# A change to a kernel

A Trainium2 kernel in raw Bass. Each change is traced through the code before it is run; then its result is given, and at the end why.

## The inputs

From the reference program:

~~~python
D_MODEL = 2048
BATCH = 1
SEQ = 256
DEPTH = 1
D_MIX = D_MODEL
D_POOL = D_MIX // 2
POOL_WINDOWS = (2, 4, 8, 16)
N_POOL_GROUPS = len(POOL_WINDOWS)
POOL_GROUP = D_POOL // N_POOL_GROUPS
D_ATTN = D_MIX - D_POOL
HEAD_DIM = 128
N_HEADS = D_ATTN // HEAD_DIM
IDX_HEADS = 16
IDX_DIM = 64
TOPK_MAX = 256
Q_BLOCK = 128
D_FF = 5632
CONV_WIDTH = 3
EPS = 1e-6
D_IN = D_POOL + 3 * D_ATTN + IDX_HEADS * IDX_DIM + IDX_DIM + IDX_HEADS
MOBA_HEADS = 8
MOBA_HEAD_DIM = 128
MOBA_WIDTH = MOBA_HEADS * MOBA_HEAD_DIM
MOBA_BLOCK = 256
MOBA_TOPK = 3
MOBA_Q_CHUNK = 64
PARTIAL_ROPE_DIM = MOBA_HEAD_DIM // 4
MLA_HEADS = 8
MLA_NOPE_DIM = 128
MLA_ROPE_DIM = 64
MLA_V_DIM = 128
MLA_Q_RANK = 512
MLA_KV_RANK = 256
MLA_WIDTH = MLA_HEADS * MLA_V_DIM
MLA_Q_BLOCK = 128
ROPE_THETA = 500000.0
D_FF_2 = -(-8 * D_MODEL // (3 * 256)) * 256
N_BRANCHES = 2
IN_SIZES = (MOBA_WIDTH, MOBA_WIDTH, MOBA_WIDTH, MLA_Q_RANK, MLA_KV_RANK, MLA_ROPE_DIM, N_BRANCHES * D_MODEL)
def setup_inputs(seed=0):
    out = dict(first_inputs(seed))
    for name, value in second_inputs(seed + 1).items():
        if name != "x":
            out[name + "_2"] = value
    return out
def setup_inputs(seed=0):
    import zlib
    import numpy as np
    out = dict(_drawn_inputs(seed))
    spreads = {}
    factors = {'pool_scale': 4.567,
     'q_norm_g': 8.0,
     'k_norm_g': 8.0,
     'ffn_norm_g': 3.956,
     'conv_b': 7.842,
     'attn_norm_2': 8.0,
     'q_norm_2': 8.0,
     'kv_norm_2': 8.0,
     'ffn_norm_2': 4.745,
     'final_norm_2': 2.813}
    for name, (base, spread) in spreads.items():
        noise = np.random.default_rng([zlib.crc32(name.encode()), seed]).standard_normal(out[name].shape)
        drawn = base * np.exp(spread * noise) if base else spread * noise
        out[name] = jnp.asarray(drawn.astype(out[name].dtype))
    for name, factor in factors.items():
        out[name] = (out[name] * factor).astype(out[name].dtype)
    return out
~~~

## The kernel

This version passes the check below. Parts that the changes do not touch are left out, as marked.

~~~python
import concourse.bass as bass
from concourse import mybir
from contextlib import ExitStack
import math
import numpy as np
F32 = mybir.dt.float32
F32R = mybir.dt.float32r
I32 = mybir.dt.int32
ALU = mybir.AluOpType
ACT = mybir.ActivationFunctionType
AX = mybir.AxisListType
P = 128
S = 256
NT = S // P
D = 2048
KT = D // P
CW = 512
KC = 2
KC_KW = 8
RING = 4
LEAD = 3
DFF = 5632
FT = DFF // P
# ... lines 24 to 27 left out
IDX_HEADS, IDX_DIM = 16, 64
KW = IDX_DIM + IDX_HEADS
# ... lines 30 to 38 left out
XT_PIECES = ((0, 1), (1, 2), (2, 4), (4, 8), (8, 12), (12, KT))
# ... lines 40 to 45 left out
def plan():
    groups, first, at, units = [], [], {}, []
    def group(*g):
        first.append(first[-1] + len(groups[-1][3]) if groups else 0)
        groups.append(g)
        return first[-1] + len(g[3])
    def put(n, *step):
        at.setdefault(n, []).append(step)
    whole = list(range(KT // KC))
    def copy_out(n, kind, *dest):
        g, lead = len(groups) - 1, 1
        put(n, "evac", kind, g, *dest)
        if kind != "stage":
# ... lines 59 to 67 left out
        if (name, half) == ("k1", 1):
            put(n + 4, "turn_copy", name, g)
            put(n + 5, "copy2", *dest)
# ... lines 71 to 77 left out
        if name in ("k1", "ka"):
            put(n + lead + (6 if name == "k1" else 8), "copy_k", u, g)
    def attend(a, which, pair):
        put(a, "scores", which, pair)
        put(a + 1, "mask", which)
        put(a + 2, "exp", which)
# ... lines 84 to 88 left out
    def residual(n, g, b, gain, quarters=None):
# ... lines 90 to 96 left out
            put(b + (7 if n < 3 else 3), "split_x", n, gain)
        else:
            put(b + 3, "times_gain", n)
        if n == 3:
            put(b + 5, "rstd")
    for n in range(4):
        put(8 + n, "square0", n)
    put(12, "rstd0")
    for n in range(2):
# ... lines 106 to 113 stand in the diff
    for half in range(2):
        for name, col in (("q1", 1024), ("k1", 2048), ("v1", 3072)):
            b = group("w_in", col + CW * half, CW, whole, "x")
            copy_out(b, "v" if name == "v1" else "stage", name, half)
            if name == "q1" and half == 0:
                for r, n in enumerate(range(12, 20)):
                    put(b + n, "topk", r)
                put(b + 20, "select")
            if name == "v1":
                attend(b + 4 - 6 * half, "one", 2 * half); attend(b + 12 - 6 * half, "one", 2 * half + 1)
    for n in range(2):
        b = group("w_in", CW * n, CW, whole, "x")
        put(b, "evac", "stage", len(groups) - 1)
        put(b + 1, "pool_d", n, len(groups) - 1); put(b + 2, "copy_d", n)
        put(b + 3, "pool_y", n); put(b + 4, "split_pool", n)
    for n in range(4):
        b = group("w_out", CW * n, CW, [0, 1, 4, 5, 6, 7, 2, 3] if n == 0 else whole, "y")
        residual(n, len(groups) - 1, b, G_FFN1, 0)
# ... lines 132 to 136 left out
    for n in range(4):
        b = group("w_down", CW * n, CW, list(range(FT // KC)), "f")
        residual(n, len(groups) - 1, b, G_ATTN2, 1)
    b = group("w_in_2", 3072, 512, whole, "x")
    put(b, "evac", "stage", len(groups) - 1); put(b + 1, "lat_square", "cq", len(groups) - 1)
    put(b + 1, "lat_blocks", "cq", len(groups) - 1)
# ... lines 143 to 146 left out
    put(b, "evac", "ckv", len(groups) - 1); put(b + 1, "lat_square", "ckv", len(groups) - 1)
    put(b + 1, "lat_blocks", "ckv", len(groups) - 1)
    for part in range(4):
        put(b + 2 + part, "move_lat", "ckv", part)
    put(b + 13, "split_lat", "ckv"); put(b + 2, "lat_rstd", "ckv"); put(b + 1, "rope", "kr", len(groups) - 1)
    put(b + 4, "turn_kr"); put(b + 5, "copy_kr")
    for name, col in (("qa", 0), ("ka", 1024), ("va", 2048)):
        b = group("w_in_2", col, CW, whole, "x")
        copy_out(b, "va" if name == "va" else "stage", name, 0)
    attend(b + 7, "moba", 0); attend(b + 15, "moba", 1)
    for n in range(3):
        b = group("w_uq_2", n, CW, [0, 1], "cq")
        copy_out(b, "stage", "qr" if n == 2 else "qn", n)
    for name, col in (("qa", 0), ("ka", 1024), ("va", 2048)):
        b = group("w_in_2", col + CW, CW, whole, "x")
        copy_out(b, "va" if name == "va" else "stage", name, 1)
    gates = [(0, 0), (1, 0), (0, 1), (1, 1), (0, 2), (1, 2), (0, 3), (1, 3)]
    for k, (ab, n) in enumerate(gates):
        if k < 4:
            b = group("w_ukv_2", CW * k, CW, [0], "ckv")
            put(b, "evac", "ukv", len(groups) - 1, k); put(b + 1, "turn_kn", k, len(groups) - 1)
# ... lines 168 to 172 left out
        put(b, "evac", "gate", len(groups) - 1, ab, n)
    for n in range(4):
        b = group("w_branch_a_2", CW * n, CW, [0, 1, 2, 3], "ya")
        put(b, "sigmoid", n); put(b, "mix_a", n, len(groups) - 1)
        b = group("w_branch_b_2", CW * n, CW, [0, 1, 2, 3], "yb")
        put(b, "mix_b", n, len(groups) - 1)
# ... lines 179 to 183 left out
    for n in range(4):
        b = group("w_out_2", CW * n, CW, whole, "m")
        residual(n, len(groups) - 1, b, G_FFN2, 2)
# ... lines 187 to 190 left out
    for n in range(4):
        b = group("w_down_2", CW * n, CW, list(range(FT // KC)), "f")
        if n < 3:
            residual(n, len(groups) - 1, b, None)
    return groups, first, at, units, up1, up2, b
# ... lines 196 to 205 left out
def two_layer_kernel(nc, a, out):
    groups, first, at, units, up1, up2, n_end = plan()
# ... lines 208 to 212 left out
    with ctx:
        def sb(name, shape, dt=F32, c=ctx):
            return c.enter_context(nc.sbuf_tensor(name, shape, dt))
        def sem(name):
            return ctx.enter_context(nc.semaphore(name))
# ... lines 218 to 220 left out
        xT_hi, xT_lo = xT[:, :, 0], xT[:, :, 1]
        w_raw = sb("w_raw", [P, RING, KC, CW])
        w_hi, w_lo = sb("w_hi", [P, RING, KC, CW], F32R), sb("w_lo", [P, RING, KC, CW], F32R)
        stage = sb("stage", [P, 2, NT, CW])
# ... lines 225 to 231 left out
        sumsq, meansq, rstd = sb("sumsq", [P, NT, 4]), sb("meansq", [P, NT]), sb("rstd", [P, NT])
# ... lines 233 to 240 left out
        with ExitStack() as r:
            with ExitStack() as s:
                x_in = sb("x_in", [P, KT, S], F32, s)
            with ExitStack() as s:
                over_y = [sb(f"over_y{k}", [P, 2 * CW], F32, s) for k in range(8)]
            y_hi, y_lo = sb("y_hi", [P, KT, S], F32R, r), sb("y_lo", [P, KT, S], F32R, r)
            with ExitStack() as q:
# ... lines 248 to 253 left out
                kdup = sb("kdup", [P, NT, P], F32, q)
                widx = sb("widx", [P, NT, IDX_HEADS], F32, q)
# ... lines 256 to 292 left out
        rel = half_a.rearrange("p a b -> p (a b)")
        last = stage[:].rearrange("p g t c -> p g (t c)")
        spare = w_raw[:].rearrange("p r k n -> p r (k n)")
        fgain = halves[:].rearrange("p s a b -> p (s a b)")
        acc = [[ctx.enter_context(nc.psum_tensor(f"acc{g}{t}", [P, CW], F32)) for t in range(NT)] for g in range(2)]
        T = [ctx.enter_context(nc.psum_tensor(f"bank{b}", [P, CW], F32)) for b in range(2)]
        pair_banks = ctx.enter_context(nc.psum_tensor("pair_banks", [P, 2, CW], F32))
        T += [pair_banks[:, 0], pair_banks[:, 1]]
        w_loaded = [sem(f"w_loaded{i}") for i in range(RING)]
        w_split_hi, w_split_lo, w_used = sem("w_split_hi"), sem("w_split_lo"), sem("w_used")
        acc_taken = [sem("acc_taken0"), sem("acc_taken1")]
        x_in_loaded = [sem(f"x_in_loaded{n}") for n in range(len(XT_PIECES))]
        x_loaded = [sem(f"x_loaded{n}") for n in range(4)]
        x_first_hi, x_hi_ready, x_lo_ready = sem("x_first_hi"), sem("x_hi_ready"), sem("x_lo_ready")
        w_half_loaded = [sem(f"w_half_loaded{c}") for c in range(2)]
        w_half_hi, w_half_lo = sem("w_half_hi"), sem("w_half_lo")
# ... lines 309 to 315 stand in the diff
        split_full, split_hi, split_lo = sem("split_full"), sem("split_hi"), sem("split_lo")
        copy_full, copy_done = sem("copy_full"), sem("copy_done")
        heads_mean, heads_rstd, heads_scaled, roped = sem("heads_mean"), sem("heads_rstd"), sem("heads_scaled"), sem("roped")
        rel_full, rel_done, isc_added = sem("rel_full"), sem("rel_done"), sem("isc_added")
        scores_full, scores_masked, exp_done = sem("scores_full"), sem("scores_masked"), sem("exp_done")
        lat_mean, lat_rstd = sem("lat_mean"), sem("lat_rstd")
        gates_open = sem("gates_open")
        up_moved = [sem("gate_moved"), sem("value_moved")]
        conv_seeded, conv_done, silu_done = sem("conv_seeded"), sem("conv_done"), sem("silu_done")
        hidden, hidden_hi, f_ready = sem("hidden"), sem("hidden_hi"), sem("f_ready")
        blocks_turned, blocks_moved = sem("blocks_turned"), sem("blocks_moved")
        unit_blocks, unit_moved, k_copied = sem("unit_blocks"), [sem(f"unit_moved{k}") for k in range(4)], sem("k_copied")
        p_blocks, p_moved = sem("p_blocks"), sem("p_moved")
        lat_blocks, lat_high, lat_low = sem("lat_blocks"), sem("lat_high"), sem("lat_low")
        lat_moved = [sem("cq_moved"), sem("ckv_moved")]
        mix_blocks, mix_moved = sem("mix_blocks"), sem("mix_moved")
        mix_high, mix_low = sem("mix_high"), sem("mix_low")
        x_blocks, x_high, x_low = sem("x_blocks"), sem("x_high"), sem("x_low")
        x_moved = sem("x_moved")
        dve_step, pool_step, normalised = sem("dve_step"), sem("pool_step"), sem("normalised")
        normalised_act = sem("normalised_act")
        first_tile_done, last_added, last_squared, last_rstd, before_ready, root_ready = (sem(n) for n in (
            "first_tile_done", "last_added", "last_squared", "last_rstd", "before_ready", "root_ready"))
        flat_stage = [stage[:, k].rearrange("p t c -> p (t c)") for k in range(2)]
# ... lines 340 to 569 left out
        def _(pool):
# ... lines 571 to 574 left out
            def power(n):
                pool.wait_ge(mean_ready, n + 1)
                pool.tensor_tensor(rstd[:], meansq[:], minus_half[:, 0:NT], ALU.pow).then_inc(rstd_ready, 1)
# ... lines 578 to 591 left out
            def on_rope(kind, g):
                pool.wait_ge(acc_taken[g % 2], 2 * (g // 2 + 1))
                pool.wait_ge(tables, 2)
                for t in range(NT):
# ... lines 596 to 611 left out
                    step(pool.tensor_tensor(tmp[0], x1, cs, ALU.mult))
                    step(pool.tensor_tensor(tmp[1], x2, sn, ALU.mult))
                    step(pool.tensor_tensor(tmp[2], x2, cs, ALU.mult))
                    step(pool.tensor_tensor(tmp[3], x1, sn, ALU.mult))
# ... lines 616 to 628 left out
            mine = {"headsq": on_heads, "rstd": on_rstd, "rstd0": on_rstd, "lat_rstd": on_lat, "rope": on_rope}
            for n in range(n_end + 8):
                for step_, *args in at.get(n, []):
                    if step_ in mine:
                        mine[step_](*args)
# ... lines 634 to 640 left out
        def _(pe):
# ... lines 642 to 644 left out
            free = {}
            def wait_bank(*banks):
                for b in banks:
                    if b in free:
                        pe.wait_ge(*free[b])
            def turn(bank, pos, src, part=P):
                if not turned_any:
                    pe.wait_ge(ident_loaded, 16)
                    turned_any.append(True)
                return pe.transpose(T[bank][:, pos:pos + part], src, ident[0:part, 0:part])
            def columns(c, k, width, operand, start, stop, g):
                hi, lo = operand
                slot = chunk.now % RING
                for t in range(NT):
                    o = acc[g][t][:, 0:width]
                    l, m = hi[:, t * P:(t + 1) * P], lo[:, t * P:(t + 1) * P]
# ... lines 661 to 664 left out
            def last_columns(t, c, par, ends):
                slot = (chunk.now + c) % RING
                kt = (FT // KC - RING + c) * KC
                for k in range(KC):
                    h, l = f_hi[:, kt + k, t * P:(t + 1) * P], f_lo[:, kt + k, t * P:(t + 1) * P]
                    pe.matmul(acc[par][t][:], h, w_hi[:, slot, k], start=False, stop=False)
                    pe.matmul(acc[par][t][:], h, w_lo[:, slot, k], start=False, stop=False)
                    last = pe.matmul(acc[par][t][:], l, w_hi[:, slot, k], start=False, stop=ends and k == KC - 1)
                return last
            def first_columns(c):
                slot = chunk.now % RING
                parts = [(0,), (1,)] if c < 2 else [(0, 1)]
                for ks in parts:
# ... lines 678 to 681 left out
                    for k, t in both:
                        pe.matmul(acc[0][t][:], xT_hi[:, KC * c + k, t * P:(t + 1) * P], w_hi[:, slot, k],
                                  start=c == 0 and k == 0, stop=False)
                    pe.wait_ge(x_lo_ready, kts)
                    for k, t in both:
                        pe.matmul(acc[0][t][:], xT_lo[:, KC * c + k, t * P:(t + 1) * P], w_hi[:, slot, k], start=False, stop=False)
                    pe.wait_ge(*((w_half_lo, c + 1) if ks == (0,) else (w_split_lo, c + 1)))
                    for k, t in both:
                        last = pe.matmul(acc[0][t][:], xT_hi[:, KC * c + k, t * P:(t + 1) * P], w_lo[:, slot, k],
                                         start=False, stop=c == KT // KC - 1 and k == KC - 1)
                return last
            def kw_columns(c, g):
                slot = chunk.now % RING
# ... lines 695 to 704 stand in the diff
                    return xT_hi[:, kt], xT_lo[:, kt]
                if kind in ("y", "ya"):
                    return y_hi[:, kt], y_lo[:, kt]
                if kind == "yb":
                    return y_hi[:, 8 + kt], y_lo[:, 8 + kt]
                if kind == "m":
                    return m_hl[:, kt // 4, 0, kt % 4], m_hl[:, kt // 4, 1, kt % 4]
                if kind == "f":
                    return f_hi[:, kt], f_lo[:, kt]
                if kind == "cq":
                    return cqT[:, 0, kt], cqT[:, 1, kt]
                return ckvT[:, 0, kt], ckvT[:, 1, kt]
            def stream(g, width, ks, kind, need=None, table=True):
                if g is None or g >= 2:
                    pe.wait_ge(acc_taken[group.now % 2], 2 * group.turns(2))
                in_turn = ks[:-RING] if g == len(groups) - 1 else ks
# ... lines 721 to 735 left out
                    if table:
                        run(chunk.now - 1)
                if g == len(groups) - 1:
                    for c in range(RING):
                        pe.wait_ge(w_split_lo, chunk.value(c + 1))
                        last = last_columns(0, c, group.now % 2, c == RING - 1)
                    last.then_inc(first_tile_done, 1)
                    for c in range(RING):
# ... lines 744 to 757 stand in the diff
                copies.now += 1
                free[0] = (copy_done, copies.now)
            def four(bank, pick, done, n):
                for cc in range(2):
                    for t in range(NT):
                        last = turn(bank, cc * S + t * P, pick(cc, t))
                last.then_inc(done, 1)
            def turn_copy(name, g):
                pe.wait_ge(heads_scaled, 4)
                for b in range(2):
                    wait_bank(b)
                    four(b, lambda cc, t: stage[:, g % 2, t, (2 * b + cc) * P:(2 * b + cc + 1) * P], copy_full, 1)
                    copies.now += 1
                    free[b] = (copy_done, copies.now)
            def wait_unit(name, half):
                pe.wait_ge(*unit_there([v[0:2] for v in units].index((name, half))))
            def on_rel(u):
# ... lines 775 to 778 left out
                for k in range(nh):
                    h = h0 + k
                    r = IDX_DIM * (h % 2)
                    last = pe.matmul(T[2 + h % 2][:, (k // 2) * nk:(k // 2 + 1) * nk],
                                     qiT[r:r + IDX_DIM, h // 2, blk * P:(blk + 1) * P],
                                     kiT[r:r + IDX_DIM, 0:nk], start=True, stop=True)
                last.then_inc(rel_full, 1)
                rels.now += 1
                free[2] = free[3] = (rel_done, rels.now)
# ... lines 788 to 794 left out
            def on_scores(which, pair):
# ... lines 796 to 817 left out
                free[2] = free[3] = (scores_masked, atts.now)
            def on_pv(which, pair):
# ... lines 820 to 823 left out
                for j in range(2):
                    v = operands(which, pair, j)[2]
                    pe.matmul(T[0][:, j * S:(j + 1) * S].rearrange("p (n s) -> p n s", n=2), v[:, 0],
                              tiles[:, j:3 + 2 * j:2 + j], start=True, stop=False)
                    last = pe.matmul(T[0][:, j * S + P:(j + 1) * S], v[:, 1], tiles[:, 3 + 2 * j], start=False, stop=True)
                last.then_inc(split_full, 1)
                splits.now += 1
                free[0] = (split_lo, splits.now)
            def on_pool_d(n, g):
                pe.wait_ge(const_loaded, 16 * 4)
                wait_bank(0, 1)
                pe.wait_ge(acc_taken[g % 2], 2 * (g // 2 + 1))
                for cc in range(4):
                    o, w = T[cc // 2][:, (cc % 2) * S:(cc % 2 + 1) * S], 2 * n + cc // 2
                    st = stage[:, g % 2, :, cc * P:(cc + 1) * P]
                    pe.matmul(o, st[:, 0], pool_m[:, w, 0:S], start=True, stop=False)
                    last = pe.matmul(o[:, P:S], st[:, 1], pool_m[:, w, S:KEYS], start=False, stop=True)
                    if cc % 2:
                        last.then_inc(copy_full, 1)
                        copies.now += 1
                        free[cc // 2] = (copy_done, copies.now)
            def on_pool_y(n):
# ... lines 846 to 848 left out
                for w in range(2):
                    for dc in range(2):
                        o = T[2 + w][:, dc * S:(dc + 1) * S]
# ... lines 852 to 856 left out
                    free[2 + w] = (split_lo, splits.now)
            def on_turn_kr():
                wait_bank(0)
                roped_n[0] += 1
                pe.wait_ge(roped, roped_n[0])
                turn(0, 0, krd[:, 0])
                turn(0, P, krd[:, 1]).then_inc(copy_full, 1)
                copies.now += 1
                free[0] = (copy_done, copies.now)
            def on_turn_kn(k, g):
                wait_bank(0)
                pe.wait_ge(acc_taken[g % 2], 2 * (g // 2 + 1))
# ... lines 869 to 875 stand in the diff
                for step_, *args in at.get(n, []):
                    if step_ in mine:
                        mine[step_](*args)
            def warm(count):
                for _ in range(count):
                    pe.matmul(acc[1][0][:], y_lo[:, 0, 0:P], y_lo[:, 0:2].rearrange("p k s -> p (k s)"), start=True, stop=True)
            pe.wait_ge(warm_set, 1)
            warm(6)
            def feed_forward(need):
                whole = list(range(KT // KC))
# ... lines 886 to 891 left out
            while g < len(groups):
                name, col, width, ks, kind = groups[g]
# ... lines 894 to 920 left out
        def _(act):
# ... lines 922 to 925 left out
            def split(name, width):
# ... lines 927 to 931 left out
                act.activation(in_slot(w_hi, slot, width), in_slot(w_raw, slot, width), ACT.Copy).then_inc(w_split_hi, 1)
                chunk.now += 1
            def finished(g):
                act.wait_ge(w_used, first[g] + len(groups[g][3]))
            def taken(g):
                return acc_taken[g % 2], 2 * (g // 2 + 1)
            def stage_free(g):
                turned_ = [u + 1 for u, v in enumerate(units) if v[2] < g and v[2] % 2 == g % 2]
                if turned_:
                    act.wait_ge(unit_blocks, turned_[-1])
                    if units[turned_[-1] - 1][0] == "k1":
                        act.wait_ge(k_copied, 1)
            def on_evac(kind, g, *dest):
                finished(g)
                if kind in ("stage", "ckv", "ukv"):
                    stage_free(g)
                name, _, width, _, _ = groups[g]
# ... lines 949 to 951 left out
                for t in range(NT):
                    scale = rstd[:, t:t + 1]
# ... lines 954 to 956 left out
                    src = acc[g % 2][t][:, 0:width]
# ... lines 958 to 963 left out
                    else:
                        o = stage[:, g % 2, t, 0:width]
                    if kind == "ukv":
                        act.activation(vb[:, dest[0] % 2, t].rearrange("p (h e) -> p h e", h=2),
                                       src.rearrange("p (h a e) -> p h a e", h=2, a=2)[:, :, 1], ACT.Copy, scale=scale)
                        o = o.rearrange("p (h a e) -> p h a e", h=2, a=2)[:, :, 0]
                        src = src.rearrange("p (h a e) -> p h a e", h=2, a=2)[:, :, 0]
                    act.activation(o, src, ACT.Copy, scale=scale).then_inc(acc_taken[g % 2], 1)
            def copied(out_, bank, width=CW, scale=1.0):
# ... lines 973 to 984 stand in the diff
                act.wait_ge(gqk_ready, 1)
                for b in range(2):
                    o = k1T[:, 4 * half + 2 * b:4 * half + 2 * b + 2].rearrange("p a b -> p (a b)")
                    copied(o, b, CW, gqk[:])
            def on_copy_k(u, g):
                name, half, _ = units[u]
                act.wait_ge(*unit_there(u))
                if name == "k1":
                    act.wait_ge(gqk_ready, 1)
                if units[u][0:2] == ("ka", 1):
                    act.wait_ge(scores_full, 6)
                for q in range(4):
                    o = k1T[:, 4 * half + q] if name == "k1" else kaT[:, q]
                    last = act.activation(o.rearrange("p (n k) -> p n k", n=2 * 4), turned(keys_turned(u), q), ACT.Copy,
                                          scale=gqk[:] if name == "k1" else HD ** -0.5)
                last.then_inc(k_copied, 1)
            def on_relu(u):
# ... lines 1002 to 1005 left out
                act.activation(rel[:, 0:CW], T[2][:], ACT.Relu)
                act.activation(rel[:, CW:2 * CW], T[3][:], ACT.Relu).then_inc(rel_done, 1)
            def on_exp(which):
# ... lines 1009 to 1022 left out
            def on_copy_kr():
                copies.now += 1
                act.wait_ge(copy_full, copies.now)
                act.activation(krT[:, 0], T[0][:, 0:S], ACT.Copy).then_inc(copy_done, 1)
            def on_copy_kn(k):
                copied(knT[:, k % 2].rearrange("p a b -> p (a b)"), 0)
            def high(outs, bank, gain=None):
# ... lines 1030 to 1032 left out
                for k, o in enumerate(outs):
                    w = CW // n
                    scale = 1.0 if gain is None else cols[:, gain + k:gain + k + 1]
                    last = act.activation(o, T[bank][:, k * w:(k + 1) * w], ACT.Copy, scale=scale)
# ... lines 1037 to 1044 left out
            def on_split_x(n, gain):
                n_x[0] += 1
                act.wait_ge(x_moved, 256 * n_x[0])
                for q in range(4):
                    k = 4 * n + q
                    act.activation(xT_hi[:, k].rearrange("p (n k) -> p n k", n=2 * 4), x_turned(q), ACT.Copy,
# ... lines 1051 to 1055 left out
            def on_split_lat(kind):
                k, nq, _, _, o, gain = latents(kind)
                act.wait_ge(lat_moved[k], 256)
                for q in range(nq):
                    last = act.activation(o[:, 0, q].rearrange("p (n k) -> p n k", n=2 * 4), turned_latent(kind, q), ACT.Copy,
                                          scale=cols[:, gain + q:gain + q + 1])
                last.then_inc(lat_high, 1)
            def on_split_mix(n):
                act.wait_ge(mix_moved, 256 * (n + 1))
                for q in range(4):
                    act.activation(m_hl[:, n, 0, q].rearrange("p (n k) -> p n k", n=2 * 4), turned(flat_half, q),
                                   ACT.Copy).then_inc(mix_high, 1)
            def square(src, k, dest, last_layer=False):
                if n_squared[0]:
                    act.wait_ge(squared, n_squared[0])
                bin_ = T[2 + k][:] if last_layer else junk[:, k * CW:(k + 1) * CW]
                act.activation(bin_[:, 0:src.shape[1]], src, ACT.Square, accum_out=dest).then_inc(squared, 1)
                n_squared[0] += 1
            def on_square(g, n):
                for t in range(NT):
                    act.wait_ge(acc_taken[g % 2], 2 * (g // 2) + t + 1)
                    square(x[:, t, n * CW:(n + 1) * CW], t, sumsq[:, t, n:n + 1], g > G_UP2)
            def on_lat_square(kind, g):
                act.wait_ge(*taken(g))
                k, w = (0, 512) if kind == "cq" else (1, 256)
                for t in range(NT):
                    square(stage[:, g % 2, t, 0:w], t, lsum[:, k, t:t + 1])
# ... lines 1083 to 1085 left out
                    square(x[:, t, n * CW:(n + 1) * CW], t, sumsq[:, t, n:n + 1])
            def on_rstd():
                n_rstd[0] += 1
            def on_angles():
                act.wait_ge(angles, 1)
                act.activation(sin[:], sin[:], ACT.Sin).then_inc(tables, 1)
                act.activation(cos[:], cos[:], ACT.Sin).then_inc(tables, 1)
            def on_sigmoid(n):
                for k in range(2):
# ... lines 1095 to 1101 stand in the diff
                    "lat_square": on_lat_square, "rstd": on_rstd, "sigmoid": on_sigmoid,
                    "square0": on_square0, "rstd0": on_rstd, "angles": on_angles}
            def run(n):
                for step_, *args in at.get(n, []):
                    if step_ in mine:
                        mine[step_](*args)
            def input_high(c):
                if any(lo_ == KC * c for lo_, _ in XT_PIECES):
                    act.wait_ge(x_in_loaded[[lo_ for lo_, _ in XT_PIECES].index(KC * c)], 16)
                for kt in range(KC * c, KC * (c + 1)):
                    act.activation(xT_hi[:, kt], x_in[:, kt], ACT.Copy,
                                   scale=cols[:, G_ATTN1 + kt:G_ATTN1 + kt + 1]).then_inc(x_hi_ready, 1)
            w_begin = weight_view(*groups[0][0:3], 0)[0]
            act.dma_start(w_raw[:, 0, 0], w_begin[:, 0]).then_inc(w_half_loaded[0], 16)
            act.dma_start(w_raw[:, 0, 1], w_begin[:, 1]).then_inc(w_loaded[0], 16)
            for c in range(2):
# ... lines 1118 to 1121 left out
                act.activation(w_hi[:, c, 0], w_raw[:, c, 0], ACT.Copy).then_inc(w_half_hi, 1)
                loads[c].now += 1
                act.wait_ge(w_loaded[c], loads[c].sixteens())
                act.activation(w_hi[:, c, 1], w_raw[:, c, 1], ACT.Copy).then_inc(w_split_hi, 1)
# ... lines 1126 to 1129 left out
            def evacuate(par):
                act.wait_ge(w_used, chunk.value(-LEAD - 1))
                act.wait_ge(rstd_ready, n_rstd[0])
                for t in range(NT):
                    v = stage[:, par].rearrange("p a c -> p (a c)").rearrange("p (q t c) -> p q t c", t=NT, c=P)[:, :, t]
                    act.activation(v, acc[par][t][:].rearrange("p (q c) -> p q c", q=4), ACT.Copy,
                                   scale=rstd[:, t:t + 1]).then_inc(acc_taken[par], 1)
            def seed(half, par, dest, j, base):
# ... lines 1138 to 1140 left out
                for q in range(4):
                    k = CONV_COL + base + q
                    last = act.activation(dest[:, q], stage[:, par].rearrange("p t c -> p (t c)")[:, q * S:(q + 1) * S],
# ... lines 1144 to 1150 left out
            def hidden_high(j):
# ... lines 1152 to 1154 left out
                act.activation(f_hi[:, bass.ds(j * 4, 4)], half_b, ACT.Copy).then_inc(hidden_hi, 1)
            def gate_silu(par):
                act.wait_ge(w_used, chunk.value(-LEAD - 1))
                act.wait_ge(rstd_ready, n_rstd[0])
                for t in range(NT):
                    act.activation(half_a.rearrange("p (t a) b -> p t (a b)", t=NT)[:, t], acc[par][t][:], ACT.Silu,
                                   scale=rstd[:, t:t + 1]).then_inc(acc_taken[par], 1)
            def product_high(j):
                moves.now += 1
                act.wait_ge(blocks_moved, 16 * moves.sixteens())
                act.activation(f_hi[:, bass.ds(j * 4, 4)], half_b, ACT.Copy).then_inc(hidden_hi, 1)
            def feed_forward(layer, g0):
# ... lines 1167 to 1172 left out
                def pair(j):
# ... lines 1174 to 1179 left out
                    for c in range(2 * KT // KC):
# ... lines 1181 to 1195 left out
            while g < len(groups):
# ... lines 1197 to 1200 left out
                name, _, width, ks, _ = groups[g]
# ... lines 1202 to 1215 left out
            for t in range(NT):
# ... lines 1217 to 1220 left out
                act.activation(v, v, ACT.Copy, scale=last_r[:, t:t + 1]).then_inc(normalised_act, 1)
# ... lines 1222 to 1224 left out
        def _(dve):
# ... lines 1226 to 1232 left out
                ins.then_inc(dve_step, 1)
                step_n.now += 1
            def linked():
                dve.wait_ge(dve_step, step_n.value())
            def split(width):
                slot = chunk.now % RING
                chunk.now += 1
                dve.wait_ge(w_split_hi, chunk.value())
                dve.tensor_tensor(in_slot(w_lo, slot, width), in_slot(w_raw, slot, width),
# ... lines 1242 to 1255 stand in the diff
                    st = stage[:, g % 2, t]
                    if step_n.now:
                        linked()
                    link(dve.tensor_tensor(hsq[:], st, st, ALU.mult))
                    linked()
                    link(dve.tensor_reduce(hsum[:, t], hsq[:].rearrange("p (h e) -> p h e", h=4), AX.X, ALU.add))
                linked()
                mul, add = (1.0, HD * EPS) if name == "q1" else (1.0 / HD, EPS)
                dve.tensor_scalar(hmean[:], hsum[:], mul, add, ALU.mult, ALU.add).then_inc(heads_mean, 1)
            def on_headscale(name, g):
                n_heads[0] += 1
                dve.wait_ge(heads_rstd, n_heads[0])
                for t in range(NT):
                    st = stage[:, g % 2, t].rearrange("p (h e) -> p h e", h=4)
                    last = dve.tensor_tensor(st, st, hrstd[:, t].unsqueeze(2).to_broadcast([P, 4, HD]), ALU.mult)
                last.then_inc(heads_scaled, 1)
            def on_isc(u):
# ... lines 1273 to 1276 left out
                for k in range(nh):
                    r = rel[:, (k % 2) * CW + (k // 2) * nk:(k % 2) * CW + (k // 2 + 1) * nk]
                    w = widx[:, blk, h0 + k:h0 + k + 1]
                    if h0 + k == 0:
                        last = dve.tensor_scalar(o, r, w, None, ALU.mult)
                    else:
                        linked()
                        last = dve.scalar_tensor_tensor(o, r, w, o, ALU.mult, ALU.add)
# ... lines 1285 to 1299 left out
            def on_select():
# ... lines 1301 to 1303 left out
                link(dve.tensor_scalar(sel[:], sel[:], 0.5, BIG, ALU.subtract, ALU.mult))
# ... lines 1305 to 1321 left out
            def on_norm(which, pair):
# ... lines 1323 to 1325 left out
                for blk in range(2):
                    nk = P * (blk + 1)
                    v = pbuf[:, blk * S:blk * S + 2 * nk].rearrange("p (j n) -> p j n", j=2)
                    link(dve.tensor_tensor(v, v, pinv[:, 2 * blk:2 * blk + 2].unsqueeze(2).to_broadcast([P, 2, nk]), ALU.mult))
# ... lines 1330 to 1360 left out
            def on_lat_blocks(kind, g):
                _, nq, blocks_, _, _, _ = latents(kind)
                dve.wait_ge(acc_taken[g % 2], 2 * (g // 2 + 1))
# ... lines 1364 to 1384 left out
            def on_blocks(u, g):
# ... lines 1386 to 1391 left out
                else:
                    dve.wait_ge(acc_taken[g % 2], 2 * (g // 2 + 1))
# ... lines 1394 to 1405 left out
            def on_res(g, n):
                finished(g)
                for t in range(NT):
                    v = x[:, t, n * CW:(n + 1) * CW]
                    dve.tensor_tensor(v, acc[g % 2][t][:], v, ALU.add).then_inc(acc_taken[g % 2], 1)
                if g < G_UP2:
                    for t in range(NT):
                        dve.wait_ge(acc_taken[g % 2], 2 * (g // 2) + t + 1)
                        block_turn(flat_stage[0], x[:, t, n * CW:(n + 1) * CW], t).then_inc(x_blocks, 1)
            def mean(sums):
# ... lines 1416 to 1418 left out
                dve.tensor_scalar(meansq[:], meansq[:], 1.0 / D, EPS, ALU.mult, ALU.add).then_inc(mean_ready, 1)
# ... lines 1420 to 1453 left out
            def on_lat_rstd(kind):
# ... lines 1455 to 1458 left out
                dve.tensor_scalar(lmean[:, k], lsum[:, k], by / (512, 256)[k], by * EPS, ALU.mult, ALU.add).then_inc(lat_mean, 1)
            def on_mix_a(n, g):
                finished(g)
                dve.wait_ge(gates_open, n + 1)
                for t in range(NT):
                    v = gate[:, n, 0, t]
                    dve.tensor_tensor(v, acc[g % 2][t][:], v, ALU.mult).then_inc(acc_taken[g % 2], 1)
            def on_mix_b(n, g):
                finished(g)
                for t in range(NT):
                    v = gate[:, n, 1, t]
                    dve.tensor_tensor(v, acc[g % 2][t][:], v, ALU.mult).then_inc(acc_taken[g % 2], 1)
                dve.wait_ge(acc_taken[g % 2], 2 * (g // 2 + 1))
# ... lines 1472 to 1477 left out
            mine = {"evac_kw": on_evac_kw, "headsq": on_headsq, "headscale": on_headscale, "blocks": on_blocks, "isc": on_isc, "topk": on_topk,
# ... lines 1479 to 1486 left out
            def input_low(kts):
                for kt in kts:
                    dve.wait_ge(*((x_first_hi, kt + 1) if kt < KC else (x_hi_ready, kt + 1 - KC)))
                    dve.scalar_tensor_tensor(xT_lo[:, kt], x_in[:, kt], cols[:, G_ATTN1 + kt:G_ATTN1 + kt + 1],
                                             xT_hi[:, kt].bitcast(F32), ALU.mult, ALU.subtract).then_inc(x_lo_ready, 1)
            dve.memset(y_lo[:, 0:2].bitcast(F32), 1.0).then_inc(warm_set, 1)
            dve.memset(minus_half[:], -0.5).then_inc(consts_set, 1)
            def input_first_high(kt):
                dve.wait_ge(x_in_loaded[kt], 16)
                dve.tensor_scalar(xT_hi[:, kt], x_in[:, kt], cols[:, G_ATTN1 + kt:G_ATTN1 + kt + 1], None,
                                  ALU.mult).then_inc(x_first_hi, 1)
# ... lines 1498 to 1517 left out
            dve.tensor_tensor(gqk[:], cols[:, G_Q:G_Q + 1], cols[:, G_K:G_K + 1], ALU.mult).then_inc(gqk_ready, 1)
            def turn_up(half, par):
                ups[half].now += 2
                dve.wait_ge(acc_taken[par], ups[half].value())
                dve.transpose(blocks_at[half], stage[:, par].rearrange("p t c -> p (t c)")).then_inc(blocks_turned, 1)
# ... lines 1523 to 1537 left out
            def multiply():
# ... lines 1539 to 1541 left out
                dve.tensor_tensor(half_b, half_a, half_b, ALU.mult).then_inc(hidden, 1)
# ... lines 1543 to 1547 left out
            def product(par):
# ... lines 1549 to 1555 left out
                dve.sem_inc(acc_taken[par], 2)
            def turn_blocks():
                linked()
                dve.transpose(stage[:, 1].rearrange("p t c -> p (t c)"),
                              stage[:, 0].rearrange("p t c -> p (t c)")).then_inc(blocks_turned, 1)
# ... lines 1561 to 1607 left out
            for t in range(NT):
# ... lines 1609 to 1619 left out
                for u in (x[:, t, 0:CW], v, x[:, t, CW:2 * CW]):
                    dve.tensor_scalar(u, u, r, None, ALU.mult).then_inc(normalised, 1)
# ... lines 1622 to 1655 left out
~~~

## The check

Each version is built for the chip and then run in the instruction-level simulator with its race detector on. The run must end, and the outputs must be finite and agree with the reference within bounds. A version can fail by a data race, a semaphore race, a deadlock, NaN or inf, wrong values, a read of memory that it has not written, or a refusal by the build. The simulator fills memory that was never written with NaN and refuses most reads of bytes that still belong to an earlier tile. The race detector takes semaphore waits and drains, with what follows from them, as order. Queue order serves between TensorE's matmuls and transposes, except in the row-tile case below; on another engine it does not order a compute instruction's write after an earlier compute instruction's read, whatever the distance. It also counts as data races, when nothing orders them, two engines on one PSUM bank and 32-partition quadrant, reads included; two matmuls from different row tiles of one tiling mode into one bank and quadrant; and two Pool instructions in which different Q7 cores both read or both write the same 16 partitions, the cores being counted from each operand's start partition. A wait on an engine's compute instruction covers its earlier compute instructions. Most reads of SBUF or PSUM bytes last written under another tensor's name are refused, padding included.

## Change 1, to the kernel above

~~~diff
--- before.py
+++ after.py
@@ -106,8 +106,8 @@
         b = group("w_in", 4096 + CW * n, CW, whole, "x")
         copy_out(b + (5 if n == 0 else 0), "stage", "qi", n)
     b = group("w_in", 5120, KW, list(range(KT // KC_KW)), "kw")
-    put(b, "copy_kw", len(groups) - 1); put(b + 1, "turn_kw", len(groups) - 1); put(b + 1, "evac_kw")
-    put(b + 3, "turn_ki"); put(b + 4, "copy_ki")
+    put(b, "evac_kw", len(groups) - 1)
+    put(b + 2, "turn_ki", len(groups) - 1); put(b + 3, "copy_ki")
     for k, u in enumerate((0, 2, 3, 1, 4, 5)):
         put(b + 7 + 2 * k, "rel", u); put(b + 8 + 2 * k, "relu", u); put(b + 8 + 2 * k, "isc", u)
     put(b + 19, "load_pool")
@@ -309,7 +309,6 @@
         const_loaded, ident_loaded, gains_loaded, taps_loaded, pool_loaded = (sem(n) for n in (
             "const_loaded", "ident_loaded", "gains_loaded", "taps_loaded", "pool_loaded"))
         fgain_loaded, stored = sem("fgain_loaded"), sem("stored")
-        kw_turned, kw_scaled = sem("kw_turned"), sem("kw_scaled")
         gqk_ready, angles, tables = sem("gqk_ready"), sem("angles"), sem("tables")
         warm_set = sem("warm_set")
         consts_set, squared, mean_ready, rstd_ready = sem("consts_set"), sem("squared"), sem("mean_ready"), sem("rstd_ready")
@@ -695,10 +694,12 @@
                 hi, lo = in_slot(w_hi, slot, KW), in_slot(w_lo, slot, KW)
                 for k in range(KC_KW):
                     kt = c * KC_KW + k
-                    h, l, o = hi[:, k * KW:(k + 1) * KW], lo[:, k * KW:(k + 1) * KW], acc[g][0][0:KW, 0:S]
-                    pe.matmul(o, h, xT_hi[:, kt], start=kt == 0, stop=False)
-                    pe.matmul(o, h, xT_lo[:, kt], start=False, stop=False)
-                    last = pe.matmul(o, l, xT_hi[:, kt], start=False, stop=kt == KT - 1)
+                    h, l = hi[:, k * KW:(k + 1) * KW], lo[:, k * KW:(k + 1) * KW]
+                    for t in range(NT):
+                        o, rows = acc[g][t][:, 0:KW], slice(t * P, (t + 1) * P)
+                        pe.matmul(o, xT_hi[:, kt, rows], h, start=kt == 0, stop=False)
+                        pe.matmul(o, xT_hi[:, kt, rows], l, start=False, stop=False)
+                        last = pe.matmul(o, xT_lo[:, kt, rows], h, start=False, stop=kt == KT - 1)
                 return last
             def stationary(kind, kt):
                 if kind == "x":
@@ -744,14 +745,7 @@
                         last_columns(1, c, group.now % 2, c == RING - 1).then_inc(w_used, 1)
                     chunk.now += RING
                 group.now += 1
-            def turn_kw(g):
-                wait_bank(0)
-                pe.wait_ge(acc_taken[g % 2], 2 * (g // 2 + 1))
-                for t in range(NT):
-                    last = turn(0, t * KW, stage[0:KW, g % 2, 0, t * P:(t + 1) * P], KW)
-                last.then_inc(kw_turned, 1)
-                free[0] = (kw_scaled, NT)
-            def turn_ki():
+            def turn_ki(g):
                 wait_bank(0)
                 turn(0, 0, kdup[:, 0])
                 turn(0, P, kdup[:, 1]).then_inc(copy_full, 1)
@@ -869,7 +863,7 @@
                 four(0, lambda cc, t: stage[:, g % 2, t, 2 * cc * P:(2 * cc + 1) * P], copy_full, 1)
                 copies.now += 1
                 free[0] = (copy_done, copies.now)
-            mine = {"turn_kw": turn_kw, "turn_ki": turn_ki, "turn_copy": turn_copy, "rel": on_rel, "scores": on_scores,
+            mine = {"turn_ki": turn_ki, "turn_copy": turn_copy, "rel": on_rel, "scores": on_scores,
                     "pv": on_pv, "pool_d": on_pool_d, "pool_y": on_pool_y,
                     "turn_kr": on_turn_kr, "turn_kn": on_turn_kn}
             def run(n):
@@ -973,12 +967,6 @@
                 copies.now += 1
                 act.wait_ge(copy_full, copies.now)
                 act.activation(out_, T[bank][:, 0:width], ACT.Copy, scale=scale).then_inc(copy_done, 1)
-            def on_copy_kw(g):
-                finished(g)
-                stage_free(g)
-                for t in range(NT):
-                    act.activation(stage[0:KW, g % 2, 0, t * P:(t + 1) * P], acc[g % 2][0][0:KW, t * P:(t + 1) * P],
-                                   ACT.Copy).then_inc(acc_taken[g % 2], 1)
             def on_copy_ki():
                 copied(kiT[:], 0, S)
             def on_copy2(name, half):
@@ -1095,7 +1083,7 @@
                     act.wait_ge(acc_taken[k], last_gate[k])
                 v = gate[:, n].rearrange("p a b c -> p (a b c)")
                 act.activation(v, v, ACT.Sigmoid).then_inc(gates_open, 1)
-            mine = {"evac": on_evac, "copy_kw": on_copy_kw, "copy_ki": on_copy_ki, "copy2": on_copy2, "copy_k": on_copy_k, "relu": on_relu, "exp": on_exp,
+            mine = {"evac": on_evac, "copy_ki": on_copy_ki, "copy2": on_copy2, "copy_k": on_copy_k, "relu": on_relu, "exp": on_exp,
                     "copy_d": on_copy_d, "move_p_rest": on_move_p_rest, "copy_kr": on_copy_kr, "copy_kn": on_copy_kn,
                     "split_y": on_split_y, "split_x": on_split_x, "move_x_rest": on_move_x_rest, "move_mix_rest": on_move_mix_rest, "split_pool": on_split_pool,
                     "split_lat": on_split_lat, "split_mix": on_split_mix, "square": on_square,
@@ -1242,14 +1230,14 @@
                                   in_slot(w_hi, slot, width).bitcast(F32), ALU.subtract).then_inc(w_split_lo, 1)
             def finished(g):
                 dve.wait_ge(w_used, first[g] + len(groups[g][3]))
-            def on_evac_kw():
-                dve.wait_ge(kw_turned, 1)
+            def on_evac_kw(g):
+                finished(g)
                 dve.wait_ge(rstd_ready, 1)
                 for t in range(NT):
-                    r, key = rstd[:, t:t + 1], T[0][:, t * KW:t * KW + IDX_DIM]
-                    dve.tensor_scalar(widx[:, t], T[0][:, t * KW + IDX_DIM:(t + 1) * KW], r, 2.0 ** -5, ALU.mult, ALU.mult)
+                    r, key = rstd[:, t:t + 1], acc[g % 2][t][:, 0:IDX_DIM]
+                    dve.tensor_scalar(widx[:, t], acc[g % 2][t][:, IDX_DIM:KW], r, 2.0 ** -5, ALU.mult, ALU.mult)
                     dve.tensor_scalar(kdup[:, t, 0:64], key, r, None, ALU.mult)
-                    dve.tensor_scalar(kdup[:, t, 64:128], key, r, None, ALU.mult).then_inc(kw_scaled, 1)
+                    dve.tensor_scalar(kdup[:, t, 64:128], key, r, None, ALU.mult).then_inc(acc_taken[g % 2], 1)
             def on_headsq(name, g):
                 dve.wait_ge(acc_taken[g % 2], 2 * (g // 2 + 1))
                 for t in range(NT):
~~~

### Trace

1. The hunks, in order.
 - Plan: `copy_kw`, `turn_kw` and the old `evac_kw` at b+1 go. `evac_kw` now takes g at b, `turn_ki` takes g at b+2 (was b+3), and `copy_ki` is at b+3 (was b+4).
 - Semaphores `kw_turned` and `kw_scaled` go.
 - `kw_columns`: the operands swap. The output becomes `acc[g][t][:, 0:KW]` in two banks, instead of `acc[g][0][0:KW, 0:S]` in one.
 - PE: `turn_kw` goes, with its waits `wait_bank(0)` and `acc_taken` and with `free[0] = (kw_scaled, NT)`. `turn_ki` gains a parameter g. The PE table loses `turn_kw`.
 - ACT: `on_copy_kw` goes, with `finished(g)`, `stage_free(g)` and two `acc_taken` increments. The ACT table loses it too.
 - DVE: `on_evac_kw(g)` waits `finished(g)`, reads acc instead of T[0], and increments `acc_taken[g % 2]` once per t instead of `kw_scaled`.

2. Numbers. `n` runs over two "qi" groups (0 and 1) of 8 chunks each, filling chunks 0..15. The kw group is index 2 with KT // KC_KW = 16 // 8 = 2 chunks, 16 and 17. So b = 18, and KW = 64 + 16 = 80. Group 3 is q1 half 0, chunks 18..25, and group 4 is k1 half 0, from chunk 26. The kw parity is 0, so its banks are acc[0][0] and acc[0][1].

3. Are the new matmuls legal and correct? The stationary operand is `xT_hi[:, kt, rows]`, 128x128; the moving operand is `h`, 128x80; the output is 128x80 fp32, 320 bytes of a 2 KiB bank.
 - First trip c=0, k=0: kt=0, so t=0 starts bank acc[0][0] and t=1 starts acc[0][1].
 - Middle trip c=1, k=0: kt=8, with no start.
 - Last trip c=1, k=7: kt=15, with stop on the third product.
 The three products are hi·hi, hi·lo and lo·hi, the same set as before with the roles swapped. Each bank holds one group, so no other `start` clears its bits. The result has tokens on partitions, which is what the old transpose produced. `last` is the t=1 matmul, and the Trainium skill says matmuls complete in program order, so a `w_used` increment on it covers both banks.

4. Does the accumulator handover count correctly? `acc_taken[0]` gets 2 from qi 0 and then 2 from `on_evac_kw`, giving 4. Group 4 waits `acc_taken[0]` for 2 * 2 = 4, assuming `group.turns(2)` counts earlier uses of that parity. The old ACT copies also gave 2. In each trip the increment sits on the last of three DVE reads of that bank. ACT's first two increments precede kw's matmuls, because stream of group 2 waits for 2, and DVE waits for those matmuls. The two engines' increments are therefore ordered.

5. Could DVE meet another engine on those banks? `finished(2)` waits `w_used` >= 18, so both kw chunks have completed. Group 3 writes acc[1]; group 4 writes acc[0] only after step 4's count. No conflict appears.

6. Are the DVE operands sound? Each instruction has one PSUM tensor input, one `[P, 1]` scalar `r` and an SBUF output. `widx[:, t]` takes columns 64..79, which is 16; `key` takes columns 0..63. `rstd_ready` >= 1 is kept, and `rstd0` stands at step 12, before 18. All 128 columns of each kdup tile are written by the two halves.

7. What falls away with `on_copy_kw`? The kw group no longer writes stage[0]. Group 4 calls `stage_free` itself if it stages into slot 0, and its list includes units from group 0, so losing kw's call does not free the slot early.

8. Who orders the PE's read of kdup after DVE's write? Before, `turn_kw` set `free[0] = (kw_scaled, NT)`, and `wait_bank(0)` in `turn_ki` then waited `kw_scaled` >= 2. That increment sat on the instruction writing `kdup[:, t, 64:128]`, so one wait guarded both the bank and kdup. The new body is:
   `def turn_ki(g):` / `wait_bank(0)` / `turn(0, 0, kdup[:, 0])` / `turn(0, P, kdup[:, 1]).then_inc(copy_full, 1)`.
 The parameter g is used nowhere in it. The new completion signal is `acc_taken[0]` reaching 4, and no line here waits for it. Two neighbours that take g, `on_pool_d` and `on_turn_kn`, do contain `pe.wait_ge(acc_taken[g % 2], 2 * (g // 2 + 1))`.

9. Does `wait_bank(0)` still give some order? It waits only if 0 is in `free`. Among the printed setters of `free[0]`, `turn_copy` belongs to k1 half 1 and the pool, attention and kr steps come later. No printed step before 20 fills it. Any entry that did would be an ACT copy's signal, not DVE's kdup write. `ident_loaded` is a DMA signal.

10. Does a wait in the stream cover it? Group 3 starts with `acc_taken[1]` >= 2, which is the evacuation of group 1. The wait on `acc_taken[0]` for 4 comes at the start of group 4, chunk 26, after `run(20)`. Too late.

11. Does a weight wait cover it? By step 20 the PE has waited for DVE's `w_split_lo` up to chunk 20, and a wait covers DVE's earlier instructions. If DVE issued split(20) after `on_evac_kw` at step 18, that would close the hole. The DVE loop joining split and table steps is left out. The printed structure, however, is a ring of 4 with LEAD = 3, and ACT's `evacuate` waits `w_used` for `chunk.value(-LEAD - 1)`: the splitters have passed four chunks beyond the ones consumed. On that spacing splits 18 to 21 are issued before step 18's evacuation, so `w_split_lo` for chunk 20 says nothing about kdup. The separate `heads_scaled` wait in `turn_copy` fits this.

12. Is there a second casualty? `on_isc` on DVE reads `widx`, and the old chain ran through `kw_scaled`, PE, `rel_full` and `rel_done`. Its `kw_scaled` link is now gone for the first `rel` at step 25, before chunk 26. The head of `on_isc` is left out, so this stays undecided.

13. Weighing. The arithmetic, banks, counts and shapes hold. The fault is the unguarded read of kdup by two transposes at step 20. Three chunks of matmuls stand between, so DVE will probably have finished and the values would then be right; an early read would meet unwritten kdup, which is the less likely face of the same hole. The detector should report an SBUF write by DVE and a read by PE that nothing orders. The forecast is a data race on kdup, with the unseen DVE loop as the main uncertainty.

Verdict before the run: it fails with a data race (chance of passing: 10 in 100).

### Result

The version failed with a data race.

~~~text
RaceCondition: Single-core race (core 0)
READ(kdup) without proper synchronization with prior op WRITE(kdup) which is DVE instruction #53, but this READ is only synchronized with DVE instructions through #48.
Prior Instruction I-12966 : DVE TensorScalarPtr out=[dt.float32@kdup_set:[[256, 128], [1, 64]]] in=[dt.float32@acc00_set:[[512, 128], [1, 64]], dt.float32@rstd_set:[[2, 128], [1, 1]]] op0=AluOpType.mult reverse0=False op1=AluOpType.bypass reverse1=False apply_transpose=False is_tensor_scalar_addr=False is_scalar_tensor_tensor=False is_tensor_tensor_scan=False negate_second_output=False 
Current Instruction I-2675 :  PE Matmult wait:S[ident_loaded]>=16 out=[dt.float32@bank0_set:[[512, 128], [1, 128]]] in=[dt.float32@ident_set:[[128, 128], [1, 128]], dt.float32@kdup_set:[[256, 128], [1, 128]]] start_tensor_calc=True stop_tensor_calc=True is_transpose=True tile_size=(128, 128) tile_position=(0, 0) 
~~~

## Trying a fix

Step 8 found it: DVE #53, a write of `kdup` from `acc00`, is prior; PE I-2675 is the first transpose in `turn_ki`, ordered only through DVE #48 and carrying only the `ident_loaded` wait. Needed: `acc_taken[0]` >= 4 before it.

~~~diff
--- before.py
+++ after.py
@@ -748,4 +748,5 @@
             def turn_ki(g):
                 wait_bank(0)
+                pe.wait_ge(acc_taken[g % 2], 2 * (g // 2 + 1))
                 turn(0, 0, kdup[:, 0])
                 turn(0, P, kdup[:, 1]).then_inc(copy_full, 1)
~~~

The fourth `acc_taken[0]` increment sits on the last `kdup` write, so the wait covers both tiles and the earlier `widx` writes, and likely restores the chain through `copy_done` and `rel_full` to `on_isc`. `finished(2)` needs only chunks 16 and 17, so no cycle shows at step 20. What remains is a left-out reader of `stage`, or a wait that relied on the removed ACT copies. The count is sound, which outweighs that risk. Chance of passing: 89 in 100.

The patched version passed the check.

The run confirms that the one added wait removes the reported race and that no other fault stops this check; the patched version was not run on a chip. It cures the fault and keeps the whole change. The transpose of `kdup[:, 0]` also waits for the write of `kdup[:, 1]`, as it did under `kw_scaled` >= 2. The forecast's `copy_done` link to `on_isc` rests on left-out lines.

## Why change 1 failed

The rule that decides the case comes from the architecture page of the Trainium skill: engines run in parallel and are ordered only by semaphores, so a PE read needs a wait that reaches the DVE write.

Before the change, `free[0] = (kw_scaled, NT)` made `wait_bank(0)` in `turn_ki` wait for both increments, each attached to the write of `kdup[:, t, 64:128]`.

A chip is exposed too: the skill calls unsynchronised access to the same memory by independent engines a real hazard. Whether the read would actually come early is not run.

The trace in hindsight. The trace's forecast of a data race on `kdup` was right. Step 8 decided it, and step 10 rightly put the next wait for 4 at group 4, chunk 26.

Step 9 is false in "Any entry that did would be an ACT copy's signal": `on_pv` prints `free[0] = (split_lo, splits.now)`, which is not `copy_done`. No printed step before 20 sets it, so the finding stands.

Step 11 rested on the left-out DVE loop and on spacing inferred from LEAD. The message settles that doubt: PE's waits do not reach the write.

Step 12 named a possible second fault, on `widx`. The added wait covers the `widx` writes as well, since they come earlier on DVE; the path on to the first `rel` runs partly through left-out lines. The patched version passed with no such race reported.

To carry over. When a change removes a producer step that registered a bank's release semaphore, check whether that same wait also ordered a later read of an SBUF buffer. If the completion increment moves to another semaphore, find the reader's wait on the new one.
